# A change to a kernel

A Trainium2 kernel in Tile. Each change is traced through the code before it is run; then its result is given, and at the end why.

## The inputs

From the reference program:

~~~python
D_MODEL = 1024
BATCH = 1
SEQ = 1024
DEPTH = 1
DEC_BATCH = 8
DEC_SEQ = 8
PAST_LEN = 256
PAGE_SIZE = 128
D_RNN = D_MODEL
N_LRU_BLOCKS = 8
LRU_BLOCK = D_RNN // N_LRU_BLOCKS
LRU_CONV_W = 4
LRU_C = 8.0
N_HEADS = 8
HEAD_DIM = D_MODEL // (2 * N_HEADS)
V_DIM = 2 * HEAD_DIM
QK_WIDTH = N_HEADS * 2 * HEAD_DIM
V_WIDTH = N_HEADS * V_DIM
Q_BLOCK = 128
N_MEM = 256
MEM_HEADS = 4
MEM_HEAD_DIM = D_MODEL // MEM_HEADS
MEM_WIDTH = MEM_HEADS * MEM_HEAD_DIM
N_BRANCH = 3
D_FF = 3 * D_MODEL
FFN_CONV_W = 3
RMS_EPS = 1e-6
NEG_INF = -1e30
IN_SPLITS = (D_RNN, D_RNN, QK_WIDTH, QK_WIDTH, V_WIDTH, MEM_WIDTH, N_BRANCH * D_MODEL)
IN_WIDTH = sum(IN_SPLITS)
kernel_name = "hawk_diffattn_memxattn_convffn_step"
_first_inputs = setup_inputs
_narrow_inputs = setup_inputs
~~~

The reference program's inputs, by name, type and shape:

~~~text
x_prompt: float32 [1, 1024, 1024]
x_sample: float32 [8, 8, 1024]
mem_prompt: float32 [1, 256, 1024]
cache_k: float32 [1, 20, 128, 8, 2, 64]
cache_v: float32 [1, 20, 128, 8, 128]
page_table: int32 [8, 2]
cache_mem_k: float32 [1, 8, 256, 4, 256]
cache_mem_v: float32 [1, 8, 256, 4, 256]
state_lru_h: float32 [1, 8, 1024]
state_lru_conv: float32 [1, 8, 3, 1024]
state_ffn_conv: float32 [1, 8, 2, 6144]
g_pre_mix: float32 [1, 1024]
w_in: float32 [1, 1024, 9216]
w_lru_conv: float32 [1, 4, 1024]
b_lru_conv: float32 [1, 1024]
w_rg_a: float32 [1, 8, 128, 128]
b_rg_a: float32 [1, 1024]
w_rg_i: float32 [1, 8, 128, 128]
b_rg_i: float32 [1, 1024]
lru_lambda: float32 [1, 1024]
lambda_q1: float32 [1, 64]
lambda_k1: float32 [1, 64]
lambda_q2: float32 [1, 64]
lambda_k2: float32 [1, 64]
g_subln: float32 [1, 128]
g_mem: float32 [1, 1024]
w_mem_kv: float32 [1, 1024, 2048]
w_br_lru: float32 [1, 1024, 1024]
w_br_attn: float32 [1, 1024, 1024]
w_br_mem: float32 [1, 1024, 1024]
w_out: float32 [1, 1024, 1024]
g_post_mix: float32 [1, 1024]
g_pre_ffn: float32 [1, 1024]
w_up: float32 [1, 1024, 6144]
w_ffn_conv: float32 [1, 3, 6144]
b_ffn_conv: float32 [1, 6144]
w_down: float32 [1, 3072, 1024]
g_post_ffn: float32 [1, 1024]
~~~

## The kernel

This version passes the check below. Parts that the changes do not touch are left out, as marked.

~~~python
from collections import deque
from contextlib import ExitStack
import concourse.bass as bass
import concourse.tile as tile
from concourse import mybir
from concourse._compat import with_exitstack
F32 = mybir.dt.float32
F32R = mybir.dt.float32r
I32 = mybir.dt.int32
AF = mybir.ActivationFunctionType
ALU = mybir.AluOpType
AX = mybir.AxisListType.X
D = 1024
NC = 8
TP = 1024
TS = 64
T = TP + TS
# ... lines 18 to 21 left out
GROUPS = ((0, 384), (384, 384), (768, 320))
EPS = 1e-6
# ... lines 24 to 34 left out
TB = 10
RA = (1.7, 0.9)
RV = (1.7, 0.9)
RC = (1.6, 1.4)
RG = (1.0, 2.0)
RH = (1.5, 1.5)
SUM = 3
BC = 5
NY1 = 1
# ... lines 44 to 67 stand in the diff
def layer_step(ctx: ExitStack, tc: tile.TileContext, a: dict, outs: list):
    nc = tc.nc
    pe, act, dve, pool, sp = nc.tensor, nc.scalar, nc.vector, nc.gpsimd, nc.sync
    cpool = ctx.enter_context(tc.tile_pool(name="const", bufs=1))
    spool = ctx.enter_context(tc.tile_pool(name="slots", bufs=NSLOT))
    mpool = ctx.enter_context(tc.tile_pool(name="small", bufs=1))
    ppool = ctx.enter_context(tc.tile_pool(name="psum", bufs=8, space=bass.MemoryType.PSUM))
    dpool = ctx.enter_context(tc.tile_pool(name="dram", bufs=1, space=bass.MemoryType.DRAM))
# ... lines 76 to 79 left out
    def slot(shape=(128, T), dt=F32, name="s"):
        n = 1
        for d in shape[1:]:
            n *= d
        assert n <= SLOT
        return spool.tile(list(shape), dt, tag="s", name=nm(name))
    def bank(shape=(128, 512)):
        return ppool.tile(list(shape), F32, tag="b", bufs=8, name=nm("ps"))
    def tmp(n, dt=F32, bufs=TB):
        return mpool.tile([128, 384], dt, tag="t384", bufs=bufs, name=nm("t"))
    def tiny(n, bufs=24):
        return mpool.tile([128, 8], F32, tag="tiny", bufs=bufs, name=nm("y"))
    def const(shape, dt=F32, name="c"):
        return cpool.tile(list(shape), dt, name=nm(name))
    def f(x):
        return x.bitcast(F32)
# ... lines 96 to 98 left out
    def later(fn, delay=1):
        later_q.append([delay, fn])
    lanes = (deque(), deque())
    side = lanes[0]
# ... lines 103 to 117 left out
    def pump(*rates, tk=True):
        if tk:
            tick()
        for i, r in enumerate(rates):
            credit[i] += r
            while credit[i] >= 1.0:
                credit[i] -= 1.0
                advance(lanes[i])
    def drain(which=(0, 1)):
        while any(lanes[i] for i in which):
            tick()
            for i in which:
                advance(lanes[i])
    last_mm = [None]
    def load(dst, src):
        ins = sp.dma_start(dst, src)
        if last_mm[0] is not None:
            tc.add_manual_dep(ins.ins, last_mm[0].ins.name,
                              mybir.DependencyInfo(mybir.DependencyClass.NoSync, mybir.DependencyReason.SCHED_ONLY),
                              reason="queue order")
    def split(src, hi, lo, on_lo=None):
        act.copy(hi, src)
        (on_lo or dve).tensor_tensor(lo, src, f(hi), ALU.subtract)
    def mm3(ps, lh, ll, rh, rl, start, stop):
        pe.matmul(ps, lhsT=lh, rhs=rh, start=start, stop=False)
        pe.matmul(ps, lhsT=lh, rhs=rl, start=False, stop=False)
        last_mm[0] = pe.matmul(ps, lhsT=ll, rhs=rh, start=False, stop=stop)
    ident = const([128, 128], name="ident")
# ... lines 146 to 150 left out
    mhalf = const([128, 8], name="mhalf")
# ... lines 152 to 156 left out
    def cols(w, c0, width=128, k0=0, kn=8):
        return (w[k0 * 128:(k0 + kn) * 128, c0:c0 + width].rearrange("(k p) m -> p k m", p=128),
                [128, kn, width])
    class Stream:
        def __init__(self):
            self.specs = []
# ... lines 163 to 165 left out
        def load(self, i):
            if i < len(self.specs) and i not in self.raw and i not in self.hl:
                src, shape = self.specs[i][1]
                t = slot(shape, F32, "wr")
                load(t, src)
                self.raw[i] = t
        def split(self, i):
            if i < len(self.specs) and i not in self.hl:
                self.load(i)
                t = self.raw.pop(i)
                shape = self.specs[i][1][1]
# ... lines 177 to 183 stand in the diff
            i = self.i
            assert self.specs[i][0] == key, (self.specs[i][0], key)
            self.split(i)
            self.i += 1
            return self.hl.pop(i)
        def ahead(self, raw=2, sp_=1, end=None):
            n = raw + sp_ if end is None else max(0, min(raw + sp_, end - self.i))
            for j in range(min(sp_, n)):
                self.split(self.i + j)
            for j in range(sp_, n):
                self.load(self.i + j)
    W = Stream()
# ... lines 196 to 199 left out
    OFF = dict(x=0, y=D, q=2 * D, k=3 * D, v=4 * D, c=5 * D, g=6 * D)
    def add(key, spec):
        W.specs.append((key, spec))
    for p in range(8):
        for kb in range(2):
            add(("mkv", p, kb), cols(w_mkv, p * 256, 256, kb * 4, 4))
    for c in range(NC):
        add(("y", c), cols(w_in, OFF["y"] + c * 128))
        add(("x", c), cols(w_in, OFF["x"] + c * 128))
    def add_br(b, wname, lag):
        for j in range(NC + lag):
            if j < NC:
                add(("g", b, j), cols(w_in, OFF["g"] + b * D + j * 128))
            if j >= lag:
                add(("b", b, j - lag), cols(a[wname][0], (j - lag) * 128))
# ... lines 215 to 217 left out
    for hp in range(4):
        for h in (2 * hp, 2 * hp + 1):
            add(("q", h), cols(w_in, OFF["q"] + h * 128))
            add(("k", h), cols(w_in, OFF["k"] + h * 128))
            if h % 2 == 0:
                for kb in range(2):
                    add(("v", hp, kb), cols(w_in, OFF["v"] + hp * 256, 256, kb * 4, 4))
    for c in range(NC):
# ... lines 226 to 235 stand in the diff
            for m2 in range(4):
                add(("d", g, p, m2), cols(w_down, m2 * 256, 256, g * NFG, NFG))
    rawrow = slot([128, 6, 128], name="rawrow")
    rows = [rawrow[:, 0, :], rawrow[:, 1, :]]
    PV = {}
    NPV = [0, 0]
    small = deque()
    def put_small(n):
        for _ in range(n):
            if small:
                sp.dma_start(*small.popleft())
    for i, keys in enumerate((("g_mem", "g_pre_mix"),
                              ("b_lru_conv", "w_lru_conv", "b_rg_a", "b_rg_i", "lru_lambda", "g_post_mix",
                               "g_pre_ffn", "g_post_ffn", "g_subln"))):
        for key in keys:
            src = a[key]
            src = src.rearrange("o j (c p) -> (o j c) p", p=128) if len(src.shape) == 3 else \
                src.rearrange("o (c p) -> (o c) p", p=128)
            n = src.shape[0]
            small.append((rows[i][NPV[i]:NPV[i] + n, :], src))
            PV[key] = (i, NPV[i])
# ... lines 257 to 263 left out
    for i, key in enumerate(("lambda_q1", "lambda_k1", "lambda_q2", "lambda_k2")):
# ... lines 265 to 277 left out
    tiles = [(t, 128) for t in range(8)] + [(8, 64)]
    gtiles = (tiles[0:3], tiles[3:6], tiles[6:9])
    xin = {}
    def load_x(gi):
        for t, n in gtiles[gi]:
            x = slot([128, D], name="xt")
            src = a["x_prompt"][0, t * 128:(t + 1) * 128, :] if t < 8 else \
# ... lines 285 to 304 left out
    def bcast_cols(parts):
        ps = bank()
        o = 0
        for ap, n in parts:
            pe.transpose(ps[:, o:o + n], in_=ap.to_broadcast([n, 128]), identity=ident[:n, :n])
            o += n
        return ps, o
    pv = [const([128, 16], name="pv0"), const([128, NPV[1]], name="pv1")]
    def put_params(i):
        ps = bank()
# ... lines 315 to 317 left out
    def P(key, c=0):
        i, o = PV[key]
        return pv[i][:, o + c:o + c + 1]
# ... lines 321 to 326 left out
    def setup():
        put_params(1)
        ps = bank()
# ... lines 330 to 332 left out
        ps = bank([128, NC, 32])
# ... lines 334 to 362 left out
        for i, m in enumerate((4.0, -8.0)):
# ... lines 364 to 366 left out
    mss = tiny(2)
    mr = [tok_rstd(memtok[t], 128, mss[:, t:t + 1]) for t in range(2)]
    W.split(0)
    W.split(1)
    memh = [slot([128, 4, 256], F32R, "memh") for _ in range(2)]
    meml = [slot([128, 4, 256], F32R, "meml") for _ in range(2)]
    mps = [bank([128, 2, 256]) for _ in range(4)]
    for c in range(NC):
        for t in range(2):
            pe.transpose(mps[c // 2][:, c % 2, t * 128:(t + 1) * 128], in_=memtok[t][:, c * 128:(c + 1) * 128],
                         identity=ident)
    ps, n = bcast_cols([(mr[t][:, 0:1], 128) for t in range(2)])
    mrb = tmp(256)
    act.copy(mrb[:, 0:256], ps[:, 0:256])
    for c in range(NC):
        tf = tmp(256)
# ... lines 383 to 389 stand in the diff
        g0, gn = GROUPS[gi]
        xt = [xin.pop(t) for t, n in gtiles[gi]]
        ss = tiny(3)
        rr = [(tok_rstd(xt[i], n, ss[:n, i:i + 1])[:n, 0:1], n) for i, (t, n) in enumerate(gtiles[gi])]
        yield False
        yield False
        ps, _ = bcast_cols(rr)
        rb = tmp(gn)
        act.copy(rb[:, 0:gn], ps[:, 0:gn])
        for c in range(NC):
            ps = bank()
            o = 0
# ... lines 402 to 410 stand in the diff
            split(hf[:, 0:gn], hh[c][:, g0:g0 + gn], hl[c][:, g0:g0 + gn])
            if c % 2 == 1:
                yield False
    def dense(wh, wl, ah, al, g, nk=8, rate=()):
        g0, gn = GROUPS[g]
        ps = bank()
        for k in range(nk):
            if k == nk // 2:
                pump(*[r / 2 for r in rate], tk=False)
            mm3(ps[:, 0:gn], wh(k), wl(k), ah[k][:, g0:g0 + gn], al[k][:, g0:g0 + gn], k == 0, k == nk - 1)
        return ps
    def unit(key, evac, ah=hh, al=hl, gs=(0, 1, 2), rate=(1.0,), raw=2, w=None):
        wh, wl = w or W.get(key)
        for n, g in enumerate(gs):
            ps = dense(lambda k: wh[:, k, :], lambda k: wl[:, k, :], ah, al, g, rate=rate)
            evac(g, ps)
            if n == 0:
                W.ahead(raw)
            pump(*[r / 2 for r in rate])
    def units(keys, evacs, ah, al, seq, rate=(1.0,), between=None):
        ws = [W.get(k) for k in keys]
        for n, gs in enumerate(seq):
# ... lines 433 to 443 left out
        ps = bank([128, 2, 256])
# ... lines 445 to 450 left out
    def mem_piece(p):
        wb = [W.get(("mkv", p, kb)) for kb in range(2)]
        W.ahead(raw=PRAW, sp_=PSP)
        ps = bank([128, 2, 256])
        for t in range(2):
            for k in range(NC):
                wh, wl = wb[k // 4]
                xh = memh[k // 4][:, k % 4, t * 128:(t + 1) * 128]
                xl = meml[k // 4][:, k % 4, t * 128:(t + 1) * 128]
# ... lines 460 to 465 left out
        dst = (o_mk if p < 4 else o_mv)[0, 0, :, p % 4, :].rearrange("(t p) d -> p t d", p=128)
# ... lines 467 to 486 left out
    drain()
    def finish():
        drain()
# ... lines 490 to 493 left out
    for key in ("w_rg_a", "w_rg_i"):
        t = slot([128, NC, 128], name="wrg")
        sp.dma_start(t, a[key][0].rearrange("n c d -> c n d"))
        wh, wl = slot([128, NC, 128], F32R, "wrgh"), slot([128, NC, 128], F32R, "wrgl")
# ... lines 498 to 508 left out
        g0, gn = GROUPS[g]
# ... lines 510 to 515 left out
    def conv(pad, sv, hist, out, wcol, bcol, g0=0, g1=T):
# ... lines 517 to 531 left out
    def lru(c):
# ... lines 533 to 537 left out
        xh, xl = slot((128, T), F32R, "xch"), slot((128, T), F32R, "xcl")
# ... lines 539 to 541 left out
        for _ in range(LRU_LAG):
# ... lines 543 to 545 left out
        for g, (g0, gn) in enumerate(GROUPS):
# ... lines 547 to 584 left out
        for half in range(2):
# ... lines 586 to 598 left out
        def evac_y(g, ps, y=y):
# ... lines 600 to 612 left out
    mh = [None] * NC
    ml = [None] * NC
    def branch(b, loader, rate, on_m, lag=LAG):
# ... lines 616 to 619 left out
        for j in range(NC + lag):
# ... lines 621 to 632 left out
            if j == lag - 1:
                drain()
# ... lines 635 to 653 left out
    def split_tile(src):
        hi = slot((128, T), F32R, "bh")
        lo = slot((128, T), F32R, "bl")
# ... lines 657 to 696 left out
    def v_chunks(hp):
# ... lines 698 to 703 left out
        for t, n in tiles:
            ps = bank()
            for k in range(NC):
                wh, wl = wb[k // 4]
                xh = hh[k][:, t * 128:t * 128 + n]
                xl = hl[k][:, t * 128:t * 128 + n]
# ... lines 710 to 718 left out
            else:
# ... lines 720 to 726 left out
                if t % 4 == 3:
                    dst = vp_v[(t - 3) * 128:(t + 1) * 128, hp * 256:(hp + 1) * 256].rearrange("(i p) m -> p i m", p=128)
# ... lines 729 to 733 left out
    def subln_sums(sq, n):
        ps = bank()
        nt = (n + 127) // 128
        for i in range(nt):
            m = min(128, n - i * 128)
            pe.matmul(ps[0:m, i:i + 1], lhsT=sq[:, i * 128:i * 128 + m], rhs=ones[:, 0:1], start=True, stop=True)
        return ps
    def rstd_of(ps, n, count):
        nt = (n + 127) // 128
        v = tiny(nt)
        r = tiny(nt)
        full = n // 128
        pieces = ([(128, 0, full)] if full else []) + ([(n - full * 128, full, nt)] if nt > full else [])
        for m, i0, i1 in pieces:
            dve.tensor_scalar(out=v[0:m, i0:i1], in0=ps[0:m, i0:i1], scalar1=1.0 / count, scalar2=EPS,
                              op0=ALU.mult, op1=ALU.add)
            pool.tensor_tensor(r[0:m, i0:i1], v[0:m, i0:i1], mhalf[0:m, i0:i1], ALU.pow)
        return [(r[0:min(128, n - i * 128), i:i + 1], min(128, n - i * 128)) for i in range(nt)]
    def attn(h):
# ... lines 753 to 757 left out
        for t in range(7 + AVL + BC):
# ... lines 759 to 796 left out
            if u >= 0 and u % 2 == 0:
                p = u // 2
                ps, _ = bcast_cols(sums.pop(p))
# ... lines 800 to 802 left out
            if t < 8:
# ... lines 804 to 806 left out
                pss = {}
# ... lines 808 to 816 left out
                mx = tiny(4)
# ... lines 818 to 865 left out
        ps = bank()
# ... lines 867 to 870 left out
    def load_pages(h, bg, which):
        src = a["cache_k" if which == 0 else "cache_v"][0]
# ... lines 873 to 882 left out
    def sattn(h):
# ... lines 884 to 902 left out
        def scores(bg):
# ... lines 904 to 914 left out
            act.activation(out=pr[:, 0:320], in_=ps[:, 0:320], func=AF.Exp, scale=0.125, bias=st[:, 1:2],
                           accum_out=st[:, 2:3])
# ... lines 917 to 982 left out
    for hp in range(4):
        for h in (2 * hp, 2 * hp + 1):
# ... lines 985 to 987 left out
            def evac_q(g, ps):
                g0, gn = GROUPS[g]
                n = min(gn, TP - g0)
                cs = slice(g0, g0 + n)
# ... lines 992 to 1047 left out
    def mem_attn(hm):
# ... lines 1049 to 1057 left out
        for t in range(8):
# ... lines 1059 to 1083 left out
            if t < 4:
                for qt in (2 * t, 2 * t + 1):
# ... lines 1086 to 1094 left out
                    act.activation(out=pr[:, 0:256], in_=ps[:, 0:256], func=AF.Exp, scale=0.0625, bias=st[:, 1:2],
                                   accum_out=st[:, 2:3])
# ... lines 1097 to 1102 left out
    def smem(hm):
# ... lines 1104 to 1106 left out
        def load_m(bg, src):
            ts_ = [slot([128, 2, 2, 256], name="mpg") for _ in range(2)]
# ... lines 1109 to 1112 left out
        def trans(bg):
            k = K.pop(bg)
            kt = [slot([128, 4, 256], name="mkT") for _ in range(2)]
            for i in range(2):
                for dc in range(2):
                    ps = bank([128, 2, 256])
                    for b in range(2):
                        for pg in range(2):
                            pe.transpose(ps[:, b, pg * 128:(pg + 1) * 128], in_=k[i][:, b, pg, dc * 128:(dc + 1) * 128],
                                         identity=ident)
                    (act.copy if dc else dve.tensor_copy)(kt[dc][:, 2 * i:2 * i + 2, :], ps)
            KT[bg] = kt
        def scores(bg):
# ... lines 1126 to 1135 left out
            act.activation(out=pr[:, 0:256], in_=ps[:, 0:256], func=AF.Exp, scale=0.0625, bias=st[:, 1:2],
                           accum_out=st[:, 2:3])
# ... lines 1138 to 1170 left out
        for step in (trans, scores, weights, values, out):
            for bg in range(2):
                step(bg)
                if step is scores:
                    V[bg] = load_m(bg, cvv)
                yield False
        for vc in range(2):
            put_br(1, 2 * hm + vc, slice(TP, T), ost[:, vc, :])
    for c in range(NC):
        qh, ql = slot([128, TP], F32R, "cqh"), slot([128, TP], F32R, "cql")
        if c % 2 == 0:
            load_mkv(c // 2)
        def evac_c(g, ps):
            g0, gn = GROUPS[g]
            n = min(gn, TP - g0)
            split(ps[:, 0:n], qh[:, g0:g0 + n], ql[:, g0:g0 + n])
            if g == 2:
                act.copy(MSQ[c // 4][:, (c // 2) % 2, c % 2, :, 0:8], ps[:, n:n + TS].rearrange("p (b q) -> p b q", b=NB))
        unit(("c", c), evac_c, rate=RC, raw=1)
        MQ[c] = (qh, ql)
        if c % 2 == 1:
# ... lines 1192 to 1246 stand in the diff
        act.activation(out=sq[:, 0:gn], in_=src, func=AF.Square)
        if key not in ssq:
# ... lines 1249 to 1278 stand in the diff
        return opt[name, p]
# ... lines 1280 to 1338 stand in the diff
        for k in range(nk):
            mm3(ps[:, 0:gn], wh(k), wl(k), *xs(k), first and k == 0, last and k == nk - 1)
        return ps
    sfc = a["state_ffn_conv"].rearrange("o b j d -> (o b j) d")
    fcs_v = o_fcs.rearrange("o b j d -> (o b j) d")
    acc = [None] * NC
    ffh = {}
# ... lines 1346 to 1352 left out
    ff_d = [dpool.tile([128, T], F32, name=f"ffd{j}") for j in range(NFF)]
    def load_fs(j):
        t = tmp(256)
        sp.dma_start(t[0:16, 0:256].rearrange("p (s c) -> p s c", s=2), sfc_v[:, :, j * 128:(j + 1) * 128])
        def put():
            ps = bank()
            for s in range(2):
                pe.transpose(ps[:, s * 16:(s + 1) * 16], in_=t[0:16, s * 128:(s + 1) * 128], identity=ident[:16, :16])
# ... lines 1361 to 1365 left out
        ps = bank()
# ... lines 1367 to 1374 left out
    def ffn_tail(j, pads):
        fo = mpool.tile([128, 2, 18], F32, tag="fo", bufs=6, name=nm("fo"))
        cs = []
        for s, m in ((1, NFF + j), (0, j)):
            pad, sv = pads[s]
            c = slot(name="cv")
            for _ in conv_steps(pad, sv, 2, c, lambda t: pf[:, t * 48 + m:t * 48 + m + 1], pf[:, 144 + m:145 + m]):
                yield False
            pool.tensor_copy(fo[:, s, 0:2], pad[:, TP:TP + 2])
            pool.tensor_copy(fo[:, s, 2:18].rearrange("p (b j) -> p b j", b=NB), sv[:, :, 8:10])
            cs.append(c)
# ... lines 1386 to 1389 left out
        v, c = cs
        dve.tensor_tensor(v, c, v, ALU.mult)
        later(lambda: sp.dma_start(ff_d[j], v))
        yield False
        put_fo(j, fo)
        yield False
    def pads_of(j, s):
        pad = slot([128, 2 + TP], name="up")
        sv = spad(2)
# ... lines 1399 to 1431 stand in the diff
        return [(i, min(128, gn - i * 128)) for i in range((gn + 127) // 128)]
    def put_tok(g, src, half, dst, eng):
        for i, n in pieces(g):
            ps = bank([128, 4, 128])
            for q in range(4):
                pe.transpose(ps[0:n, q, :], in_=src(4 * half + q)[:, i * 128:i * 128 + n], identity=ident)
            if dst is None:
                ptl[g, i] = ps
            else:
                eng(dst[g, i][0:n, half * 512:(half + 1) * 512], ps[0:n].rearrange("p a b -> p (a b)"))
    def tail_x(g):
# ... lines 1443 to 1465 stand in the diff
        dve.tensor_scalar(out=sct[m][:, 0:gn], in0=o, scalar1=P("g_post_ffn", m), scalar2=None, op0=ALU.mult)
        if m == 5:
            for i, n in pieces(g):
                ytl[g, i] = slot([128, D], name="ytl")
# ... lines 1470 to 1477 stand in the diff
            r = rr[i][0]
            y, x = ytl[g, i], xtl[g, i]
            for half in (1, 0):
                c = slice(half * 512, half * 512 + 512)
                yh = ptl[g, i][0:n].rearrange("p a b -> p (a b)") if half else y[0:n, c]
                dve.scalar_tensor_tensor(out=y[0:n, c], in0=yh, scalar=r, in1=x[0:n, c], op0=ALU.mult, op1=ALU.add)
            t0 = g0 + i * 128
            dst = o_yp[0, t0:t0 + n, :] if t0 < TP else o_ys.rearrange("b t d -> (b t) d")
            sp.dma_start(dst, y[0:n])
        yield False
    def ff_prep(fg):
        ks = range(fg * NFG, (fg + 1) * NFG)
        for k in ks:
            ffl[k] = slot((128, T), F32R, "ffl")
        cuts = [slice(g0, g0 + gn) for g0, gn in GROUPS] if fg == 0 else [slice(0, T)]
        for cut in cuts:
            for k in ks:
                load(f(ffl[k])[:, cut], ff_d[k][:, cut])
                if len(cuts) == 1:
                    yield False
        for k in ks:
            ffh[k] = slot((128, T), F32R, "ffh")
        yield False
        for cut in cuts:
# ... lines 1502 to 1509 stand in the diff
    raws, sums_, wops = {}, {}, {}
    def raw_w(i):
        if i >= len(items):
            return
        j, n = items[i]
        key = j, n[-1] == "g"
        if key not in raws:
            raws[key] = []
            for s in range(2):
                src, shape = cols(w_up, s * 3 * D + j * 128)
                t = slot(shape, F32, "wr")
                load(t, src)
                raws[key].append(t)
        return raws[key]
    def prep_op(i):
        if i >= len(items) or i in wops:
            return
        j, n = items[i]
        gt, vl = (t.rearrange("p k m -> p (k m)") for t in raw_w(i))
        if n == "S2":
            sums_[j] = slot([128, 2, 512], name="ws")
        s1, s2 = (sums_[j][:, x] for x in range(2)) if j in sums_ else (None, None)
        lo_, hi_ = slice(0, 512), slice(512, 1024)
        if n == "S2":
            dve.tensor_tensor(s1, vl[:, lo_], vl[:, hi_], ALU.add)
            dve.tensor_tensor(s2, s1, gt[:, lo_], ALU.subtract)
        elif n == "S3":
            dve.tensor_tensor(gt[:, lo_], gt[:, lo_], vl[:, lo_], ALU.subtract)
        elif n == "S4":
            dve.tensor_tensor(gt[:, hi_], gt[:, hi_], s2, ALU.subtract)
        src = dict(A11=gt[:, lo_], A12=gt[:, hi_], A21=vl[:, lo_], A22=vl[:, hi_], S1=s1, S2=s2,
                   S3=gt[:, lo_], S4=gt[:, hi_])[n[0:3]]
        w = slot([128, 2, 4, 128], F32R, "wop")
        split(src, w[:, 0].rearrange("p k m -> p (k m)"), w[:, 1].rearrange("p k m -> p (k m)"), pool)
        wops[i] = w
        if n in ("S4", "A22g"):
# ... lines 1546 to 1572 stand in the diff
    def op_rhs(name):
        def rhs(k):
            x = opt[name, k]
            return x[:, G0], x[:, G1]
        return rhs
    def g2_rhs(half):
        return lambda k: h2x[4 * half + k]
    for j in range(NP1):
        fsput.pop(j)()
    def gates2(s):
        s["pg"] = s.get("pg") or pads_of(s["j"], 0)
        return s["pg"]
    def vals2(s):
# ... lines 1586 to 1591 stand in the diff
            blk[j] = dict(j=j)
        s = blk[j]
        with_g = j >= NP1
        prep_op(i)
        w = wops.pop(i)
        if n == "A11":
            ps = piece(w, op_rhs("B11"), 384, None, True, True)
            s["p1"] = tmp(384)[:, 0:384]
            act.copy(s["p1"], ps[:, 0:384])
        elif n == "A12":
            ps = piece(w, op_rhs("B21"), 384, None, True, True)
            dve.tensor_tensor(gates2(s)[0][:, 2:2 + 384], s["p1"], ps[:, 0:384], ALU.add)
        elif n == "S2":
            ps = piece(w, op_rhs("T2"), 384, None, True, True)
            s["u2"] = s.pop("p1")
            dve.tensor_tensor(s["u2"], s["u2"], ps[:, 0:384], ALU.add)
        elif n == "S3":
            ps = piece(w, op_rhs("T3"), 384, None, True, True)
            s["u3"] = tmp(384)[:, 0:384]
# ... lines 1611 to 1629 left out
        if n[-1] == "g" or with_g and n[0] == "A":
            half = int(n[2]) - 1
# ... lines 1632 to 1637 left out
            else:
                if half == 0:
                    s["v"] = piece(w, g2_rhs(0), 320, None, True, False)
                else:
                    piece(w, g2_rhs(1), 320, s["v"], False, True)
                    evac_pad(*vals2(s), 2, 2, s.pop("v"))
        if n == "A22g" or n == "S4" and with_g:
            side.append(ffn_tail(j, (s["pg"], s["pv"])))
            del blk[j]
        if n in ("A12", "A11g"):
            raw_w(next((q for q in range(i, len(items)) if items[q][0] != j or (items[q][1][-1] == "g") != (n[-1] == "g")),
                       len(items)))
        if n == "S3" and NP1 <= j + 1 < NFF:
            fsput[j + 1] = load_fs(j + 1)
        if n == "S4" and j + 1 in fsput:
            fsput.pop(j + 1)()
        if n == "A22" and j == NFF - 1:
            lanes[1].append(ff_prep(0))
            W.ahead(1, 1)
        pump(RP, RP)
    drain((1,))
    for fg in range(NG):
        if fg + 1 < NG:
            lanes[1].append(ff_prep(fg + 1))
        fh = [ffh.pop(fg * NFG + k) for k in range(NFG)]
        fl = [ffl.pop(fg * NFG + k) for k in range(NFG)]
# ... lines 1664 to 1669 stand in the diff
            for m2 in range(4):
                wh, wl = W.get(("d", fg, p, m2))
                for i in range(2):
                    m = 2 * m2 + i
                    for g in ((p,) if last else (0, 1, 2)):
                        g0, gn = GROUPS[g]
                        ps = dense(lambda k: wh[:, k, i * 128:(i + 1) * 128], lambda k: wl[:, k, i * 128:(i + 1) * 128],
                                   fh, fl, g, NFG)
                        o = acc[m][:, g0:g0 + gn]
                        if fg == 0:
                            act.copy(o, ps[:, 0:gn])
                        else:
# ... lines 1682 to 1699 stand in the diff
         ((1, 1, 256, 4, 256), 'float32'), ((1, 1, 256, 4, 256), 'float32'),
         ((1, 1, 1024), 'float32'), ((1, 1, 3, 1024), 'float32'), ((1, 1, 2, 6144), 'float32'),
         ((1, 8, 8, 8, 2, 64), 'float32'), ((1, 8, 8, 8, 128), 'float32'),
         ((1, 8, 1024), 'float32'), ((1, 8, 3, 1024), 'float32'), ((1, 8, 2, 6144), 'float32')]
_INS = ['x_prompt', 'x_sample', 'mem_prompt', 'cache_k', 'cache_v', 'page_table', 'cache_mem_k', 'cache_mem_v',
        'state_lru_h', 'state_lru_conv', 'state_ffn_conv',
        'g_pre_mix', 'w_in', 'w_lru_conv', 'b_lru_conv', 'w_rg_a', 'b_rg_a', 'w_rg_i', 'b_rg_i', 'lru_lambda',
        'lambda_q1', 'lambda_k1', 'lambda_q2', 'lambda_k2', 'g_subln', 'g_mem', 'w_mem_kv',
        'w_br_lru', 'w_br_attn', 'w_br_mem', 'w_out', 'g_post_mix',
        'g_pre_ffn', 'w_up', 'w_ffn_conv', 'b_ffn_conv', 'w_down', 'g_post_ffn']
def kernel(**inputs):
# ... lines 1711 to 1713 left out
    from concourse import mybir as _mybir
    from concourse.bass_utils import run_bass_kernel_spmd as _run
# ... lines 1716 to 1721 left out
    for i, (shape, dtype) in enumerate(_OUTS):
        dt = _mybir.dt.from_np(_np.dtype(dtype))
        outs.append(nc.dram_tensor(f"out_{i}_dram", shape, dt, kind="ExternalOutput").ap())
# ... lines 1725 to 1728 left out
~~~

## The check

Each version is built for the chip and then run in the instruction-level simulator with its race detector on. The run must end, and the outputs must be finite and agree with the reference within bounds. A version can fail by a data race, a semaphore race, a deadlock, NaN or inf, wrong values, a read of memory that it has not written, or a refusal by the build. The simulator fills memory that was never written with NaN and refuses most reads of bytes that still belong to an earlier tile. Tile gives a tile its slot at its first write; tiles of one tag take their slots in the order in which the code first writes them, while other ready work may be reordered; a deadlock over slots is found when the kernel is built.

## Change 1, to the kernel above

~~~diff
--- before.py
+++ after.py
@@ -44,24 +44,18 @@
 AVL = 6
 LT = 3
 YT = 8
-TG = 1
-GL = 2
 WD = 4
 XD = 5
 RU = (1.5, 2.0)
-NYX = 3
 NYF = 4
-XL = 5
 RP = 1.0
 OPA = 2
 NP1 = 2
 LAG0 = 3
 RB = (1.0, 1.0)
 NY2 = 1
-RO = (3.0, 3.0)
-OW = (1, 1)
-NYO = 2
-X2D = 3
+RO = 1.5
+MD = 2
 RD = 2.0
 RF = 0.5
 @with_exitstack
@@ -177,7 +171,7 @@
                 hi = slot(shape, F32R, "wh")
                 lo = slot(shape, F32R, "wl")
                 (dve.tensor_copy if i == 1 else act.copy)(hi, t)
-                eng = dve if self.specs[i][0][0] == "mkv" and i % 2 else pool
+                eng = dve if self.specs[i][0][0] in ("mkv", "o") and i % 2 else pool
                 eng.tensor_tensor(lo, t, f(hi), ALU.subtract)
                 self.hl[i] = (hi, lo)
         def get(self, key):
@@ -226,10 +220,9 @@
         add(("c", c), cols(w_in, OFF["c"] + c * 128))
     add_br(1, "w_br_attn", NC)
     add_br(2, "w_br_mem", LAG)
-    for g in range(3):
-        for j in range(NC):
-            add(("o", g, j), cols(a["w_out"][0], j * 128))
-    O_END = len(W.specs)
+    O_START = len(W.specs)
+    for k in range(NC):
+        add(("o", k), cols(a["w_out"][0], 0, D, k, 1))
     NG = NFF // NFG
     for g in range(NG):
         for p in range(3 if g == NG - 1 else 1):
@@ -383,7 +376,6 @@
         dve.scalar_tensor_tensor(out=tf[:, 0:256], in0=mps[c // 2][:, c % 2, :], scalar=P("g_mem", c),
                                  in1=mrb[:, 0:256], op0=ALU.mult, op1=ALU.mult)
         split(tf[:, 0:256], memh[c // 4][:, c % 4, :], meml[c // 4][:, c % 4, :])
-    xs_d = [dpool.tile([128, T], F32, name=f"xsd{c}") for c in range(NC)]
     hh = [slot((128, T), F32R, "hh") for _ in range(NC)]
     hl = [slot((128, T), F32R, "hl") for _ in range(NC)]
     def prep_x(gi):
@@ -402,9 +394,6 @@
             for i, (t, n) in enumerate(gtiles[gi]):
                 pe.transpose(ps[:, o:o + n], in_=xt[i][:n, c * 128:(c + 1) * 128], identity=ident[:n, :n])
                 o += n
-            xr = tmp(gn)
-            (dve.tensor_copy if c % 2 else act.copy)(xr[:, 0:gn], ps[:, 0:gn])
-            act.dma_start(xs_d[c][:, g0:g0 + gn], xr[:, 0:gn])
             hf = tmp(gn)
             dve.scalar_tensor_tensor(out=hf[:, 0:gn], in0=ps[:, 0:gn], scalar=P("g_pre_mix", c), in1=rb[:, 0:gn],
                                      op0=ALU.mult, op1=ALU.mult)
@@ -1192,55 +1181,46 @@
             side.append(mem_attn(c // 2))
             lanes[1].append(smem(c // 2))
     branch(1, load_br(0), RG, spill_m(1), NC)
-    ms2 = [dpool.tile([128, T], F32, name=f"ms2_{j}") for j in range(NC)]
-    KEEP = 5
+    ms2 = dpool.tile([D, T], F32, name="ms2")
+    ms2_v = ms2.rearrange("(k p) t -> p k t", p=128)
     G0, G1, G2 = (slice(g0, g0 + gn) for g0, gn in GROUPS)
-    mx_ = [[None] * NC for _ in range(3)]
-    def split_m(j, s):
-        for g in range(2):
-            x = slot((128, T), F32R, "mx")
-            mx_[g][j] = (x[:, G0], x[:, G1])
-            g0, gn = GROUPS[g]
-            split(s[:, g0:g0 + gn], *mx_[g][j])
+    ORDER = (0, 3, 1, 4, 2, 5, 6, 7, 8)
+    NTOK = [n for t, n in tiles]
+    mt = {}
+    def m_slots(t):
+        mt[t] = (slot([128, NC, 128], F32R, "mh"), slot([128, NC, 128], F32R, "ml"))
+    def m_load(t):
+        n = NTOK[t]
+        m_slots(t)
+        load(f(mt[t][1])[:, :, 0:n], ms2_v[:, :, t * 128:t * 128 + n])
+    def m_split(t):
+        n = NTOK[t]
+        hi, lo = mt[t]
+        split(f(lo)[:, :, 0:n], hi[:, :, 0:n], lo[:, :, 0:n])
     def final_m(j, s):
-        if j < KEEP:
-            later(lambda: sp.dma_start(ms2[j], s))
-        else:
-            later(lambda: sp.dma_start(ms2[j][:, G2], s[:, G2]))
-            split_m(j, s)
-        if j >= KEEP:
-            lo, hi = ((0, 2), (2, 4), (4, 5))[j - KEEP]
-            for i in range(lo, hi):
-                t = slot(name="ml")
-                load(t[:, 0:768], ms2[i][:, 0:768])
-                split_m(i, t)
-    def third_m():
-        parts = []
-        for i in range(6):
-            x = slot((128, T), F32R, "m2")
-            parts += [x[:, 320 * q:320 * q + 320] for q in range(3)]
-            while len(parts) >= 2 and parts:
-                j = next(j for j in range(NC + 1) if j == NC or mx_[2][j] is None)
-                if j == NC:
-                    break
-                t = tmp(320)
-                load(t[:, 0:320], ms2[j][:, G2])
-                mx_[2][j] = (parts.pop(0), parts.pop(0))
-                yield False
-                split(t[:, 0:320], *mx_[2][j], pool)
-                yield False
+        def store():
+            sp.dma_start(ms2[j * 128:(j + 1) * 128, :], s)
+        later(store) if j < NC - 1 else store()
+        for t in ORDER[0:MD]:
+            if j == 0:
+                m_slots(t)
+            hi, lo = mt[t]
+            c = slice(t * 128, (t + 1) * 128)
+            split(s[:, c], hi[:, j, :], lo[:, j, :])
+        if j >= 4:
+            for k in range(*((0, 1), (1, 2), (2, 3), (3, 4))[j - 4]):
+                W.split(O_START + k)
+        if j == 5:
+            xrow(ORDER[0])
+            sp.dma_start(gB, a["g_post_mix"].to_broadcast([128, D]))
+    xrows = {}
+    def xrow(t):
+        n = NTOK[t]
+        xrows[t] = slot([128, D], name="xr")
+        load(xrows[t][0:n], a["x_prompt"][0, t * 128:t * 128 + n, :] if t < 8 else a["x_sample"].rearrange("b t d -> (b t) d"))
+    gB = slot([128, D], name="gB")
     branch(2, load_br(1), RH, final_m)
-    x2_d = [dpool.tile([128, T], F32, name=f"x2d{c}") for c in range(NC)]
-    ob01 = [slot(name="ob") for _ in range(NC)]
-    ob2 = []
-    def ob(j, g):
-        if g < 2:
-            return ob01[j][:, GROUPS[g][0]:GROUPS[g][0] + GROUPS[g][1]]
-        if not ob2:
-            for _ in range(3):
-                x = slot(name="ob2")
-                ob2.extend(x[:, 320 * q:320 * q + 320] for q in range(3))
-        return ob2[j]
+    x2_d = dpool.tile([T, D], F32, name="x2d")
     ssq = {}
     def add_sq(key, src, gn):
         sq = tmp(gn)
@@ -1249,30 +1229,10 @@
             ssq[key] = sq
         else:
             dve.tensor_tensor(ssq[key][:, 0:gn], ssq[key][:, 0:gn], sq[:, 0:gn], ALU.add)
-    def norm_bc(key, gn, first=None):
-        for i in range(dict(x=NYX, f=NYF, o=NYO).get(key[0], NY1)):
-            yield False
-            if i == 0 and first:
-                first()
-        rr = rstd_of(subln_sums(ssq.pop(key), gn), gn, D)
-        for _ in range(NY2):
-            yield False
-        ps, _ = bcast_cols(rr)
-        rb = tmp(gn)
-        act.copy(rb[:, 0:gn], ps[:, 0:gn])
-        return rb
-    def residual(src, g):
-        g0, gn = GROUPS[g]
-        ts_ = {}
-        def get(j):
-            for i in range(j, min(j + 3, NC)):
-                if i not in ts_:
-                    ts_[i] = tmp(gn)
-                    load(ts_[i][:, 0:gn], src[i][:, g0:g0 + gn])
-            return ts_[j]
-        return get
     opt = {}
     h2x = [None] * NC
+    h2 = []
+    h2_n = [0]
     def opslot(name, p):
         if (name, p) not in opt:
             opt[name, p] = slot((128, T), F32R, "bop")
@@ -1280,59 +1240,81 @@
     def osplit(name, p, src, eng=None):
         x = opslot(name, p)
         split(src, x[:, G0], x[:, G1], eng)
-    def post_mix(g):
-        g0, gn = GROUPS[g]
-        xr = residual(xs_d, g)
-        rb = yield from norm_bc(("o", g), gn)
-        xr(0)
-        yield False
+    def tok_norm(ss, n):
+        v = tiny(2)
+        dve.tensor_tensor(v[0:n, 0:1], ss[0:n, 0:1], ss[0:n, 1:2], ALU.add)
+        dve.tensor_scalar(out=v[0:n, 0:1], in0=v[0:n, 0:1], scalar1=1.0 / D, scalar2=EPS, op0=ALU.mult, op1=ALU.add)
+        pool.tensor_tensor(v[0:n, 1:2], v[0:n, 0:1], mhalf[0:n, 0:1], ALU.pow)
+        return v[0:n, 1:2]
+    def post_mix(t, pss):
+        n = NTOK[t]
+        x = xrows.pop(t)
+        y = slot([128, D], name="oy")
+        half = [slice(512 * i, 512 * i + 512) for i in range(2)]
+        ss = tiny(4)
+        for i in range(2):
+            act.activation(out=y[0:n, half[i]], in_=pss[i][0:n], func=AF.Square, accum_out=ss[0:n, i:i + 1])
+        r = tok_norm(ss, n)
+        yield False
+        for i in range(2):
+            dve.scalar_tensor_tensor(out=y[0:n, half[i]], in0=pss[i][0:n], scalar=r, in1=gB[0:n, half[i]],
+                                     op0=ALU.mult, op1=ALU.mult)
+        dve.tensor_tensor(x[0:n], x[0:n], y[0:n], ALU.add)
+        ss2 = tiny(4)
+        for i in range(2):
+            act.activation(out=y[0:n, half[i]], in_=x[0:n, half[i]], func=AF.Square, accum_out=ss2[0:n, i:i + 1])
+        r2 = tok_norm(ss2, n)
+        yield False
+        act.activation(out=y[0:n], in_=x[0:n], func=AF.Copy, scale=r2)
+        load(x2_d[t * 128:t * 128 + n, :], x[0:n])
+        yield False
+        yield False
+        for i in range(2):
+            ps = bank([128, 4, 128])
+            for q in range(4):
+                pe.transpose(ps[:, q, 0:n], in_=y[0:n, i * 512 + q * 128:i * 512 + (q + 1) * 128], identity=ident[0:n, 0:n])
+            for q in range(4):
+                j = 4 * i + q
+                o = h2[j][:, t * 128:t * 128 + n]
+                if q % 2:
+                    act.activation(out=o, in_=ps[:, q, 0:n], func=AF.Copy, scale=P("g_pre_ffn", j))
+                else:
+                    dve.tensor_scalar(out=o, in0=ps[:, q, 0:n], scalar1=P("g_pre_ffn", j), scalar2=None, op0=ALU.mult)
+            yield False
+        h2_n[0] += 1
+    def put_ops():
+        def b(kb, half, p):
+            return h2[4 * kb + p][:, (G0, G1)[half]]
+        while h2_n[0] < 6:
+            yield True
+        for kb in range(2):
+            for p in range(4):
+                osplit(("B11", "B21")[kb], p, b(kb, 0, p))
+                yield False
+        ts_ = []
+        for p in range(4):
+            dve.tensor_tensor(b(0, 0, p), b(0, 1, p), b(0, 0, p), ALU.subtract)
+            t = tmp(384)[:, 0:384]
+            dve.tensor_tensor(t, b(1, 1, p), b(0, 0, p), ALU.subtract)
+            dve.tensor_tensor(b(0, 1, p), b(1, 1, p), b(0, 1, p), ALU.subtract)
+            dve.tensor_tensor(b(1, 0, p), t, b(1, 0, p), ALU.subtract)
+            ts_.append(t)
+            yield False
+        for p in range(4):
+            osplit("T2", p, ts_[p])
+        for name, kb, half in (("T3", 0, 1), ("T1", 0, 0), ("T4", 1, 0), ("B22", 1, 1)):
+            yield False
+            for p in range(4):
+                osplit(name, p, b(kb, half, p))
+        yield False
+        while h2_n[0] < 9:
+            yield True
         for j in range(NC):
-            o = ob(j, g)
-            x = xr(j)
-            dve.scalar_tensor_tensor(out=o, in0=o, scalar=P("g_post_mix", j), in1=rb[:, 0:gn], op0=ALU.mult, op1=ALU.mult)
-            dve.tensor_tensor(o, o, x[:, 0:gn], ALU.add)
-            add_sq(("x", g), o, gn)
-            if j % 2 == 1:
-                yield False
-        def store():
-            for j in range(NC):
-                load(x2_d[j][:, g0:g0 + gn], ob(j, g))
-        rb2 = yield from norm_bc(("x", g), gn, store)
-        for j in range(NC):
-            o = ob(j, g)
-            h = o
-            dve.scalar_tensor_tensor(out=h, in0=o, scalar=P("g_pre_ffn", j), in1=rb2[:, 0:gn],
-                                     op0=ALU.mult, op1=ALU.mult)
-            p = j % 4
-            if g == 2:
-                hi = opslot("B21" if j >= 4 else "B11", p)[:, G2]
-                lo = opslot("T2" if j >= 4 else "T1", p)[:, G2]
-                h2x[j] = (hi, lo)
-                split(h, hi, lo)
-            elif g == 0:
-                osplit("B21" if j >= 4 else "B11", p, h)
-            if j % 2 == 1:
-                yield False
-        if g == 1:
-            def b(kb, half, p):
-                return ob(4 * kb + p, half)
-            ts_ = []
-            for p in range(4):
-                dve.tensor_tensor(b(0, 0, p), b(0, 1, p), b(0, 0, p), ALU.subtract)
-                t = tmp(384)[:, 0:384]
-                dve.tensor_tensor(t, b(1, 1, p), b(0, 0, p), ALU.subtract)
-                osplit("T2", p, t, pool if p % 2 else dve)
-                ts_.append(t)
-                yield False
-            for p in range(4):
-                dve.tensor_tensor(b(0, 1, p), b(1, 1, p), b(0, 1, p), ALU.subtract)
-                osplit("T3", p, b(0, 1, p), pool if p % 2 else dve)
-                osplit("T1", p, b(0, 0, p), pool if p % 2 else dve)
-                yield False
-            for p in range(4):
-                dve.tensor_tensor(b(1, 0, p), ts_[p], b(1, 0, p), ALU.subtract)
-                osplit("T4", p, b(1, 0, p), pool if p % 2 else dve)
-                osplit("B22", p, b(1, 1, p), pool if p % 2 else dve)
+            hi = opslot("B21" if j >= 4 else "B11", j % 4)[:, G2]
+            lo = opslot("T2" if j >= 4 else "T1", j % 4)[:, G2]
+            h2x[j] = (hi, lo)
+            split(h2[j][:, G2], hi, lo)
+            if j % 2:
                 yield False
     def dense_x(wh, wl, xs, gn, nk, ps=None, first=True, last=True):
         ps = ps or bank()
@@ -1399,33 +1381,6 @@
         pool.memset(pad[:, 0:2], 0.0)
         pool.tensor_copy(sv[:, :, 0:2], FS[j][:, s, :].rearrange("p (b j) -> p b j", b=NB))
         return pad, sv
-    def post_ffn(g):
-        g0, gn = GROUPS[g]
-        xr = residual(x2_d, g)
-        rb = yield from norm_bc(("f", g), gn)
-        xr(0)
-        yield False
-        tls = [(i, min(128, gn - i * 128)) for i in range((gn + 127) // 128)]
-        yo = {i: slot([128, D], name="yo") for i, n in tls}
-        for j in range(NC):
-            o = acc[j][:, g0:g0 + gn]
-            x = xr(j)
-            dve.scalar_tensor_tensor(out=o, in0=o, scalar=P("g_post_ffn", j), in1=rb[:, 0:gn], op0=ALU.mult, op1=ALU.mult)
-            pool.tensor_tensor(o, o, x[:, 0:gn], ALU.add)
-            if j % 4 == 3:
-                yield False
-                for i, n in tls:
-                    ps = bank([128, 4, 128])
-                    for q in range(4):
-                        pe.transpose(ps[0:n, q, :], in_=acc[j - 3 + q][:, g0 + i * 128:g0 + i * 128 + n], identity=ident)
-                    (act.copy if i % 2 else dve.tensor_copy)(yo[i][0:n, (j - 3) * 128:(j + 1) * 128],
-                                                             ps[0:n].rearrange("p a b -> p (a b)"))
-                yield False
-        for i, n in tls:
-            t0 = g0 + i * 128
-            dst = o_yp[0, t0:t0 + n, :] if t0 < TP else o_ys.rearrange("b t d -> (b t) d")
-            sp.dma_start(dst, yo[i][0:n])
-        yield False
     xtl, ytl, sct, ptl = {}, {}, {}, {}
     def pieces(g):
         g0, gn = GROUPS[g]
@@ -1443,23 +1398,7 @@
         g0, gn = GROUPS[g]
         for i, n in pieces(g):
             xtl[g, i] = slot([128, D], name="xtl")
-        def fetch(half):
-            ts_ = {}
-            for j in range(4 * half, 4 * half + 4, 2):
-                x = slot([128, 2, 384], name="xl")
-                for i in range(2):
-                    load(x[:, i, 0:gn], x2_d[j + i][:, g0:g0 + gn])
-                    ts_[j + i] = x[:, i, :]
-            return ts_
-        got = {0: fetch(0)}
-        for _ in range(XL):
-            yield False
-        for half in range(2):
-            if half == 0:
-                got[1] = fetch(1)
-            put_tok(g, lambda j: got[half][j], half, xtl, act.copy)
-            for _ in range(XL if half == 0 else 1):
-                yield False
+            load(xtl[g, i][0:n], x2_d[g0 + i * 128:g0 + i * 128 + n, :])
     def tail_evac(g, m, o):
         gn = GROUPS[g][1]
         sct[m] = tmp(gn)
@@ -1470,8 +1409,9 @@
             put_tok(g, lambda j: sct[j], 0, ytl, act.copy)
     def tail_out(g, src):
         g0, gn = GROUPS[g]
-        if g != GL:
-            yield False
+        if g != 2:
+            for _ in range(NYF):
+                yield False
         put_tok(g, lambda j: src[j], 1, None, None)
         rr = rstd_of(subln_sums(ssq.pop(("f", g)), gn), gn, D)
         for i, n in pieces(g):
@@ -1502,8 +1442,8 @@
             for k in ks:
                 split(f(ffl[k])[:, cut], ffh[k][:, cut], ffl[k][:, cut])
                 yield False
-    SEVEN = ("A11", "A12", "S2", "S3", "S1", "A22", "S4")
-    items = [(j, n) for j in range(NP1) for n in SEVEN] + \
+    items = [(j, n) for j in range(NP1) for n in ("A11", "A12")] + \
+        [(j, n) for j in range(NP1) for n in ("S2", "S3", "S1", "A22", "S4")] + \
         [(j, n + "g") for j in range(NP1) for n in ("A11", "A12", "A21", "A22")] + \
         [(j, n) for j in range(NP1, NFF - 1) for n in ("A11", "A12", "S2", "A21", "S3", "S1", "A22", "S4")] + \
         [(NFF - 1, n) for n in ("A11", "A12", "A21", "A22", "S2", "S3", "S1", "S4")]
@@ -1546,27 +1486,39 @@
             del raws[j, n[-1] == "g"]
         if n == "S4":
             del sums_[j]
-    for g in range(3):
-        g0, gn = GROUPS[g]
-        if g == 1:
-            lanes[1].append(third_m())
-        if g == 2:
-            drain((1,))
-        for j in range(NC):
-            wh, wl = W.get(("o", g, j))
-            ps = dense_x(lambda k: wh[:, k, :], lambda k: wl[:, k, :], lambda k: mx_[g][k], gn, NC)
-            act.copy(ob(j, g), ps[:, 0:gn])
-            add_sq(("o", g), ps[:, 0:gn], gn)
-            W.ahead(OW[0], OW[1], O_END)
-            if g == 2 and j == 3:
+    wo = [W.get(("o", k)) for k in range(NC)]
+    h2 += [slot(name="h2") for _ in range(NC)]
+    xrow(ORDER[1])
+    for i, t in enumerate(ORDER):
+        n = NTOK[t]
+        if i + 1 >= MD and i + 1 < 9 and ORDER[i + 1] not in mt:
+            m_load(ORDER[i + 1])
+        if i + 2 >= MD and i + 2 < 9:
+            m_load(ORDER[i + 2])
+        hi, lo = mt.pop(t)
+        pss = [bank() for _ in range(2)]
+        for k in range(NC):
+            wh, wl = wo[k]
+            for c in range(2):
+                o, cs = pss[c][0:n], slice(512 * c, 512 * c + 512)
+                pe.matmul(o, lhsT=hi[:, k, 0:n], rhs=wh[:, 0, cs], start=(k == 0), stop=False)
+                pe.matmul(o, lhsT=hi[:, k, 0:n], rhs=wl[:, 0, cs], start=False, stop=False)
+                last_mm[0] = pe.matmul(o, lhsT=lo[:, k, 0:n], rhs=wh[:, 0, cs], start=False, stop=(k == NC - 1))
+            if k == 2 and i + 2 < 9:
+                xrow(ORDER[i + 2])
+            if k == 3 and i + 1 >= MD and i + 1 < 9:
+                m_split(ORDER[i + 1])
+            if i == 8 and k == 0:
                 raw_w(0)
-            if g == 2 and j >= 8 - OPA:
-                prep_op(j - (8 - OPA))
-            if g == 2 and j == 4:
                 fsput = {q: load_fs(q) for q in range(NP1)}
-            pump(*RO)
-        mx_[g] = None
-        lanes[0].append(post_mix(g))
+            if k % 2:
+                pump(RO, RO)
+        lanes[0].append(post_mix(t, pss))
+        if i == 5:
+            lanes[1].append(put_ops())
+    del wo, hi, lo
+    prep_op(0)
+    prep_op(1)
     blk = {}
     def piece(w, rhs, gn, ps, first, last):
         return dense_x(lambda k: w[:, 0, k, :], lambda k: w[:, 1, k, :], rhs, gn, 4, ps, first, last)
@@ -1586,6 +1538,9 @@
         s["pv"] = s.get("pv") or pads_of(s["j"], 1)
         return s["pv"]
     for i, (j, n) in enumerate(items):
+        if n == "S2" and j == 0:
+            while ("B22", 3) not in opt:
+                pump(1.0, 1.0)
         if n == "A11g" and j == 0:
             drain()
         if n == "A11":
@@ -1664,6 +1619,8 @@
         last = fg == NG - 1
         if last:
             W.ahead(1, WD)
+            tail_x(0)
+            tail_x(1)
         if fg == 0:
             acc = [slot(name="acc") for _ in range(NC)]
         for p in range(3 if last else 1):
@@ -1682,18 +1639,16 @@
                             dve.tensor_tensor(o, o, ps[:, 0:gn], ALU.add)
                         if last:
                             add_sq(("f", g), o, gn)
-                            if g >= TG:
-                                tail_evac(g, m, o)
+                            tail_evac(g, m, o)
                         if i == 0 and g == (p if last else 0):
                             W.ahead()
                         pump(RD, RF)
             if last:
-                side.append(tail_out(p, dict(sct)) if p >= TG else post_ffn(p))
+                side.append(tail_out(p, dict(sct)))
+                if p == 0:
+                    tail_x(2)
         if not last:
             drain((1,))
-            if fg == NG - 3:
-                for g in range(TG, 3):
-                    side.append(tail_x(g))
     finish()
 _OUTS = [((1, 1024, 1024), 'float32'), ((8, 8, 1024), 'float32'),
          ((1, 1, 1024, 8, 2, 64), 'float32'), ((1, 1, 1024, 8, 128), 'float32'),
~~~

### Trace

1. The diff in order.
   - Constants: TG, GL, NYX, XL, OW, NYO, X2D go; RO becomes 1.5; MD = 2.
   - `Stream.split` sends odd "o" entries' subtract to DVE.
   - W specs: 24 "o" column blocks become 8 row blocks `cols(a["w_out"][0], 0, D, k, 1)`, shape [128,1,1024].
   - `xs_d` and its copies and stores are removed.
   - `final_m` stores rows of one DRAM tile `ms2` and splits token tiles 0 and 3 directly; it also splits four weight blocks and loads `gB` and the first x row tile.
   - `post_mix` becomes token-major, with `tok_norm`, `h2` and `put_ops`.
   - `post_ffn` is removed; `tail_x` becomes a plain load; `tail_out` gets NYF yields for g != 2.
   - `items` is reordered; the o loop is rewritten, and a guard loop is placed before S2 of j = 0.

2. Removed names. TG appeared in `if g >= TG`, the `tail_out(...) if p >= TG` choice and `range(TG, 3)`; GL in `if g != GL`; XL in `tail_x`; O_END in the old o loop. All those lines leave. `norm_bc` and `residual` lose their printed callers. No printed line uses a missing name.

3. Weights. `cols(w, 0, 1024, k, 1)` takes rows k*128..k*128+127, giving [128,1,1024], 1024 elements in a slot. A matmul has `lhsT=hi[:, k, 0:n]` (128 features × n tokens) and `rhs=wh[:, 0, cs]` (128 × 512). The output is n × 512 fp32, exactly one 2 KiB bank. start is set at k = 0 and stop at k = 7, once per bank, because the two c halves use separate banks. The Trainium skill limits an output to one bank and clears written-bits over the bank; the two groups do not share one.

4. Are the m tiles complete before they are read? Tiles 0 and 3 get `hi[:, j, :]` at j = 0..7, all 8 planes. For tile 1 (i = 0 loads ORDER[2]), the read covers all rows of `ms2`. Stores for j < 7 go through `later(store)`, while j = 7 stores at once. Delay 1 means the second tick after the call; `branch` works through pumps between j = 6 and j = 7, but its body is left out. The earlier version called `later` at j = 4 and read that row by j = 7 in the same branch, so ticks within it are exercised. In the o loop, i = 0 issues `m_load(1)` before its first pump. The j = 6 store must therefore have left the queue between the two final_m calls; the printed lines do not contradict this.

5. MD conditions. At i = 0: i+1 = 1 < 2, skipped; i+2 = 2 loads tile 1. At i = 1: ORDER[2] is already in `mt`; ORDER[3] is loaded; at k = 3 ORDER[2] is split. At i = 7: ORDER[8] is split. At i = 8 nothing is loaded. For tile 8, n = 64, and load, split and matmul all use 0:64, so no NaN column is read. `m_split` reads f(lo), writes hi, then overwrites lo in place; Tile orders the copy before the subtract.

6. x rows and gB. `xrow(ORDER[0])` runs at j = 5, ORDER[1] before the loop, ORDER[i+2] at k = 2 for i ≤ 6: nine in all. `gB` is assigned before `branch(2, ...)` runs. Its source is a [1, 1024] DRAM row broadcast to 128 partitions; the Trainium skill allows a DMA source to repeat. The first reader is post_mix(0), traced later.

7. post_mix operands. Square reads PSUM and writes y in SBUF with accum_out to `ss` columns 0 and 1; `tok_norm` adds them, scales by 1/1024, adds EPS, and GpSimd raises to mhalf. GpSimd touches SBUF only. DVE reads one PSUM tensor plus gB. ACT and DVE share a bank on alternate q in the transposed evacuation; could they collide? Tile serializes two engines on one bank of a tile. That closes.

8. Does `put_ops` read h2 before it is full? post_mix increments `h2_n` last, in lane order. The first six of ORDER are 0,3,1,4,2,5, which is columns 0..767, exactly G0 and G1. The G2 splits wait for nine. The algebra keeps its order: b00 = b01−b00, t = b11−b00, b01 = b11−b01, b10 = t−b10. B11 and B21 are split before b00 and b10 change.

9. Is `opt["B11", k]` present at item 0? Each o tile gives four pumps of 1.5, six advances per lane. post_mix has six yields, hence seven nexts if the end costs one. Advances after i = 0 total 42 by the end of i = 7, so six post_mix end there at the latest. put_ops then gets its first advance in that pump and six in i = 8: seven operands, B11 0..3 and B21 0..2. Item 0 needs B11 only; its pump adds the last B21 before A12. Narrow, but it holds, and the count improves if ending is free. S2 is guarded by `while ("B22", 3) not in opt`. A11g has `drain()` before G2 is used. How `advance` treats `yield True` is left out.

10. Item reorder. prep S3 and S4 overwrite gt in place, after A11 and A12 of the same j have been split. `s["p1"]` for j = 0 and 1 stays live as two tmps; with four `ts_` that is six of TB = 10. `raw_w` at A12 of j = 1 finds key (0, False) still held.

11. Slots at B22: 28 operands, 8 h2, 4 raw, 2 pads make 42, plus gB, x and y of the last tokens, plus prepared operands. NSLOT is on a left-out line. A slot takes at least 4352 bytes; 208 KiB less the 15,360 bytes of tmps bounds NSLOT near 45. The margin is thin and the sum cannot be closed. The steady FFN state also needs 28 operands plus raws, sums, pads and convolutions of two blocks, so NSLOT must already be in the forties.

12. PSUM. At i = 8, tiles 6, 7 and 8 may hold six banks; transposes use the other two in turn. Eight suffice.

13. Tail. `tail_x` loads rows of `x2_d`, all nine written by post_mix and ordered by Tile. tmps at g = 1, m = 2: four old sct, old ssq, new ssq, two sct and sq are 9 of 10; `tail_out` passes its four yields in the m = 0 and 1 pumps and frees four at m = 2. `sct` is copied by `dict(sct)`.

14. Weighing. Data flow, shapes, banks and tmps close on printed lines. The riskiest accesses are item 0's read of `opt["B11", k]`, closed by the count in step 9, and the slot peak of step 11, a remaining route to a deadlock. The version is expected to pass, with that reservation.

Verdict before the run: it passes the check (chance of passing: 63 in 100).

### Result

The version passed the check. It also gave the right result on a Trainium2 chip.

## Why change 1 passed

A near version produced NaN or inf:

~~~text
NonfiniteError: ms2_16228 has 16384 nan elements, 12.5%
~~~

From that version to this one:

~~~diff
--- before.py
+++ after.py
@@ -1199,5 +1199,7 @@
         split(f(lo)[:, :, 0:n], hi[:, :, 0:n], lo[:, :, 0:n])
     def final_m(j, s):
-        later(lambda: sp.dma_start(ms2[j * 128:(j + 1) * 128, :], s))
+        def store():
+            sp.dma_start(ms2[j * 128:(j + 1) * 128, :], s)
+        later(store) if j < NC - 1 else store()
         for t in ORDER[0:MD]:
             if j == 0:
~~~

The tightest place is the last row block of `ms2`. `final_m` runs for j = 7 at the end of `branch(2, load_br(1), RH, final_m)`, and the o loop at i = 0 calls `m_load(ORDER[2])`, which reads all eight row blocks for tile 1. Its guard is `later(store) if j < NC - 1 else store()`: block 7 is written in program order before that read, so Tile has a write to order the load after.

The near version put every store into `later`, j = 7 included. The deferred store was then evidently issued only at a tick after the load had been traced. Tile derives its dependencies from the order of the code, so that load had no earlier write of block 7 to wait for. The message fits: 16384 elements at 12.5% means 131072 read, which is 128 × 8 × 128, and one of eight blocks is 128 × 128 = 16384. The message does not name the load; `m_load(1)` is likely. The rule comes from the code and Tile's tracking; the simulator's NaN fill made it visible. Blocks 0 to 6 were already out, since only one block was NaN.

The trace in hindsight. The forecast was right. Step 4 decided it: "`j = 7` stores at once" is the line that the near version lacks. It did not say that a store traced after the load gives that load nothing to wait for. Step 14's "riskiest accesses are item 0's read" is not borne out: the one break shown here is at the j = 7 store. Its "Data flow, shapes, banks and tmps close on printed lines" claims too much, since the j = 6 store of step 4 and the count of step 9 rest on left-out lines. Steps 4 (the body of `branch`), 9 (`advance`) and 11 (NSLOT) rested on left-out lines. The pass settles step 11's slot doubt and step 9's count for this build; the near run's single NaN block settles the j = 6 doubt of step 4.

To carry over. When a store is put on a deferred queue, check that it is issued in program order before the first load of those bytes, above all for the last iteration, after which no tick may come before the reader.
